# A change to a kernel

A Trainium2 kernel in Tile for eight cores. Each change is traced through the code before it is run; then its result is given, and at the end why.

## The inputs

From the reference program:

~~~python
D_MODEL = 1024
BATCH = 1
SEQ = 256
DEPTH = 2
CTX_LEN = 256
GRID_W = 64
Q_BLOCK = 128
ROPE_BASE = 10000.0
NORM_EPS = 1e-6
MLA_HEADS = 8
MLA_NOPE = 64
MLA_ROPE = 32
MLA_V = 64
Q_LORA = 256
KV_LORA = 128
MLA_WIDTH = MLA_HEADS * MLA_V
CONV_CH = 512
CONV_WIDTH = 31
DIFF_HEADS = 4
DIFF_HD = 64
DIFF_WIDTH = DIFF_HEADS * 2 * DIFF_HD
N_BRANCH = 3
IN_SPLITS = (Q_LORA, KV_LORA, MLA_ROPE, 2 * CONV_CH, DIFF_WIDTH, DIFF_WIDTH, DIFF_WIDTH, N_BRANCH * D_MODEL)
IN_COLS = Q_LORA + KV_LORA + MLA_ROPE + 2 * CONV_CH + 3 * DIFF_WIDTH + N_BRANCH * D_MODEL
N_GROUPS = 4
EXPERTS_PER_GROUP = 8
N_EXPERTS = N_GROUPS * EXPERTS_PER_GROUP
TOP_K_IN_GROUP = 2
EXPERT_FF = 256
kernel_name = 'hybrid_mla_conformer_diffattn_hmoe_block'
~~~

The reference program's inputs, by name, type and shape, before any split over the cores:

~~~text
x: bfloat16 [1, 256, 1024]
c: bfloat16 [1, 1024]
ctx: bfloat16 [1, 256, 1024]
c_ctx: bfloat16 [1024]
w_ada: bfloat16 [2, 1024, 6144]
b_ada: bfloat16 [2, 6144]
norm1_g: bfloat16 [2, 1024]
w_in: bfloat16 [2, 1024, 6048]
q_norm_g: bfloat16 [2, 256]
w_uq: bfloat16 [2, 256, 768]
kv_norm_g: bfloat16 [2, 128]
w_ukv: bfloat16 [2, 128, 1024]
conv_w: bfloat16 [2, 31, 512]
conv_b: bfloat16 [2, 512]
conv_ln_g: bfloat16 [2, 512]
conv_ln_b: bfloat16 [2, 512]
lam_q1: bfloat16 [2, 64]
lam_k1: bfloat16 [2, 64]
lam_q2: bfloat16 [2, 64]
lam_k2: bfloat16 [2, 64]
diff_subln_g: bfloat16 [2, 128]
w_o_mla: bfloat16 [2, 512, 1024]
w_o_conv: bfloat16 [2, 512, 1024]
w_o_diff: bfloat16 [2, 512, 1024]
w_out: bfloat16 [2, 1024, 1024]
norm2_g: bfloat16 [2, 1024]
w_rg: bfloat16 [2, 1024, 4]
b_rg: bfloat16 [2, 4]
w_re: bfloat16 [2, 1024, 32]
b_re: bfloat16 [2, 32]
w_gate: bfloat16 [2, 32, 1024, 256]
w_up: bfloat16 [2, 32, 1024, 256]
w_down: bfloat16 [2, 32, 256, 1024]
final_g: bfloat16 [1024]
~~~

## The kernel

This version passes the check below. Parts that the changes do not touch are left out, as marked.

~~~python
import math
import numpy as np
from concourse import mybir
import concourse.bass as bass
F32 = mybir.dt.float32
BF = mybir.dt.bfloat16
FH = mybir.dt.float16
I32 = mybir.dt.int32
ACT = mybir.ActivationFunctionType
ALU = mybir.AluOpType
AX = mybir.AxisListType
GROUPS = [list(range(8))]
EPS = 1e-6
# ... lines 14 to 26 left out
def _tables():
# ... lines 28 to 37 left out
    sind = np.concatenate([np.sin(d), -np.sin(d)], 0)
    rope_d = np.stack([cosd, sind], 1).astype(np.float32)
    rope_a = np.zeros((48, 2, 256), np.float32)
    rope_a[0:16, 0], rope_a[32:48, 0] = np.cos(a), np.cos(a)
    rope_a[0:16, 1], rope_a[32:48, 1] = np.sin(a), -np.sin(a)
    rope_k = np.zeros((8, 48, 2, 64), np.float32)
# ... lines 44 to 46 left out
    sel = np.zeros((8, 32, 4, 128), np.float16)
# ... lines 48 to 50 left out
    return rope_d, rope_a, rope_k, sel
def kernel(tc, ins, outs):
    nc = tc.nc
# ... lines 54 to 60 stand in the diff
    sel_d = nc.inline_tensor(sel_np)
    from contextlib import ExitStack
    with ExitStack() as st:
# ... lines 64 to 72 stand in the diff
                if n > 1024:
# ... lines 74 to 88 stand in the diff
                cc.wait_inc(cc.sems[0], inc, acquire=[dst])
        def a2a(dst, src, pattern):
# ... lines 91 to 139 stand in the diff
        V.tensor_copy(v64[:], tpp2[:])
        lamp = cst.tile([64, 4], F32, name="lamp")
        V.tensor_tensor(lamp[:, 0:2], v64[:, 48:50], v64[:, 50:52], op=ALU.mult)
        V.tensor_tensor(lamp[:, 2:4], v64[:, 52:54], v64[:, 54:56], op=ALU.mult)
        lps = ps([128, 4])
        T.matmul(lps[:], ones[0:64, :], lamp[:], start=True, stop=True)
        lame = cst.tile([128, 4], F32, name="lame")
        S.activation(lame[:], lps[:], ACT.Exp)
        nlam = cst.tile([128, 2], F32, name="nlam")
        V.tensor_tensor(nlam[:], lame[:, 2:4], lame[:, 0:2], op=ALU.subtract)
# ... lines 150 to 171 stand in the diff
        ropek = cst.tile([48, 2, 64], F32, name="ropek")
        selh = cst.tile([32, 4, 128], FH, name="selh")
        def load_tables():
            SY.dma_start(out=roped, in_=roped_d[:, :, :])
# ... lines 176 to 190 stand in the diff
            aps = ps([128, 6, 4])
            for j in range(6):
                for k in range(8):
                    T.matmul(aps[:, j, :], wada[l][j // 2][:, k, (j % 2) * 128 : (j % 2) * 128 + 128], cs[:, k, :, :], start=(k == 0), stop=(k == 7))
            asb = sm.tile([128, 6, 4], F32, name="asb")
            V.tensor_copy(asb[:], aps[:])
            own = sm.tile([128, 2, 6], F32, name="aown")
            for s in range(2):
                V.tensor_tensor(own[:, s, :], asb[:, :, s], asb[:, :, 2 + s], op=ALU.add)
                o = off["bada"] + l * 6
                V.tensor_tensor(own[:, s, :], own[:, s, :], vec[:, o : o + 6], op=ALU.add)
            allc = one.tile([128, 8, 12], F32, name=f"adag{l}")
            gather(allc[:], own[:].rearrange("p s j -> p (s j)"), "R p f -> S p R f")
            ada = one.tile([128, 2, 48], F32, name=f"ada{l}")
            for s in range(2):
                V.tensor_copy(ada[:, s, :].rearrange("p (r j) -> p r j", r=8), allc[:, :, s * 6 : s * 6 + 6])
            av = ada[:].rearrange("p s (q k) -> p s q k", q=6)
            res = {}
            for nm, q, g in (("1", 1, "n1"), ("2", 4, "n2")):
                sc = one.tile([128, 2, 8], F32, name=f"sc{l}{nm}")
                gv = vec[:, off[g] + 8 * l : off[g] + 8 * l + 8]
                V.scalar_tensor_tensor(sc[:], av[:, :, q, :], 1.0, bc(gv, 1, [128, 2, 8]), op0=ALU.add, op1=ALU.mult)
                res["sc" + nm] = sc[:]
            res["sh1"], res["g1"], res["sh2"], res["g2"] = (av[:, :, q, :] for q in (0, 2, 3, 5))
            return res
        def kst(ap, ns):
            return ap[:, 0:ns, :].rearrange("p s k -> p k s").unsqueeze(3).to_broadcast([128, 8, ns, 32])
        def norm_mod(xt, n, ns, sc, sh, name):
            sq = wk.tile([128, 8, n], F32, name="sq")
            S.activation(sq[:], xt, ACT.Square)
# ... lines 221 to 227 stand in the diff
            V.tensor_tensor(hv, hv, kst(sc, ns), op=ALU.mult)
            V.tensor_tensor(hv, hv, kst(sh, ns), op=ALU.add)
            return h
        def split(hi, lo, src, eng=None):
            S.copy(hi, src)
            V.tensor_tensor(lo, src, hi, op=ALU.subtract)
        W = [dict(), dict()]
        def load_proj(l):
            w = W[l]
            wi = ins["w_in"][l]
            kp = lambda ap: ap.rearrange("(k p) c -> p k c", p=128)
            w["s"] = wp.tile([128, 8, 416], BF, name="w_s")
            SY.dma_start(out=w["s"][:], in_=kp(wi[:, 0:416]))
            w["kr"] = wp.tile([128, 8, 48], BF, name="w_kr")
            PL.memset(w["kr"][:], 0.0)
            PL.tensor_copy(w["kr"][:, :, 0:16], w["s"][:, :, 384:400])
            PL.tensor_copy(w["kr"][:, :, 32:48], w["s"][:, :, 400:416])
            w["glu"] = wp.tile([128, 8, 128], BF, name="w_glu")
            SY.dma_start(out=w["glu"][:, :, 0:64], in_=kp(wi[:, bass.ds(pid * 64 + C_GLU, 64)]))
            SY.dma_start(out=w["glu"][:, :, 64:128], in_=kp(wi[:, bass.ds(pid * 64 + (C_GLU + 512), 64)]))
            w["qk"] = wp.tile([128, 8, 128], BF, name="w_qk")
            SY.dma_start(out=w["qk"][:, :, 0:64], in_=kp(wi[:, bass.ds(pid * 64 + C_DQ, 64)]))
            SY.dma_start(out=w["qk"][:, :, 64:128], in_=kp(wi[:, bass.ds(pid * 64 + C_DK, 64)]))
            w["dv"] = wp.tile([128, 8, 128], BF, name="w_dv")
            SY.dma_start(out=w["dv"][:], in_=kp(wi[:, bass.ds((pid // 2) * 128 + C_DV, 128)]))
            w["uq"] = wp.tile([128, 2, 112], BF, name="w_uq")
            PL.memset(w["uq"][:], 0.0)
            uq = ins["w_uq"][l]
            SY.dma_start(out=w["uq"][:, :, 0:80], in_=kp(uq[:, bass.ds(pid * 96, 80)]))
            SY.dma_start(out=w["uq"][:, :, 96:112], in_=kp(uq[:, bass.ds(pid * 96 + 80, 16)]))
            w["ukv"] = wp.tile([128, 128], BF, name="w_ukv")
            SY.dma_start(out=w["ukv"][:], in_=ins["w_ukv"][l][:, bass.ds(pid * 128, 128)])
            cw = wp.tile([31, 128], BF, name="w_cv")
            for i in range(2):
                SY.dma_start(out=cw[:, i * 64 : (i + 1) * 64], in_=ins["conv_w"][l][:, bass.ds(pid * 64, 64)])
            cps = ps([128, 32], BF)
            T.transpose(cps[:, 0:31], cw[:], identb[0:31, 0:31])
            cwt = wp.tile([128, 31], F32, name="cwt")
            V.tensor_copy(cwt[:], cps[:, 0:31])
            dg = wp.tile([128, 31, 128], BF, name="dg")
            for t in range(31):
                PL.tensor_scalar(dg[:, t, :], identb[:], cwt[:, t : t + 1], None, op0=ALU.mult)
# ... lines 270 to 282 stand in the diff
            w["r"] = wp.tile([128, 8, 36], F32, name="w_rf")
            PL.tensor_copy(w["r"][:], wr[:])
            br = wp.tile([1, 36], BF, name="b_r")
            SY.dma_start(out=br[:, 0:4], in_=ins["b_rg"][l : l + 1, :])
# ... lines 287 to 300 stand in the diff
        for t_ in cown:
            PL.memset(t_[:], 0.0)
        t2k = cst.tile([48, 64], F32, name="t2k")
# ... lines 304 to 310 stand in the diff
            h = norm_mod(xt, 64, 2, ada["sc1"], ada["sh1"], "h")
            hown = wk.tile([128, 2, 8, 64], FH, name="hown")
# ... lines 313 to 318 stand in the diff
                for i in range(16):
                    k, a = i // 2, i % 2
                    lw = w["s"][:, k, c * 128 : c * 128 + 128] if c < 3 else w["kr"][:, k, :]
                    T.matmul(cps[0:m, c, :], lw, hown[:, a, k, :], start=(i == 0), stop=(i == 15))
            csq = wk.tile([128, 3, 64], F32, name="csq")
            S.activation(csq[:], cps[:, 0:3, :], ACT.Square)
            ssp = ps([128, 2, 64])
# ... lines 326 to 335 stand in the diff
                rc = rr[:, 0:64] if c < 2 else rr[:, 64:128]
                V.scalar_tensor_tensor(cn[:, c, :], cps[:, c, :], vec[:, gi : gi + 1], rc, op0=ALU.mult, op1=ALU.mult)
            co = cown[l]
            split(co[:, 0, 0:3, :], co[:, 1, 0:3, :], cn[:, 0:3, :])
# ... lines 340 to 342 left out
            V.tensor_tensor(cn[0:48, 3, :], cn[0:48, 3, :], t2k[:], op=ALU.add)
            split(co[0:48, 0, 3, :], co[0:48, 1, 3, :], cn[0:48, 3, :])
            cG = g8.tile([128, 8, 2, 4, 64], FH, name="cG", tag="g8")
            gather(cG[:].rearrange("p r a k t -> p r (a k t)"), co[:].rearrange("p a k t -> p (a k t)"), "R p f -> S p R f")
            gps = ps([128, 8, 64])
            for i in range(16):
# ... lines 349 to 357 stand in the diff
            if l == 0:
                for s in range(2):
                    src = uu[:, :, 32 * s : 32 * s + 32]
                    hi = up[64 * s : 64 * s + 64, 0, 15:271].rearrange("p (r j) -> p r j", j=32)
                    lo = up[64 * s : 64 * s + 64, 1, 15:271].rearrange("p (r j) -> p r j", j=32)
                    V.tensor_copy(hi, src)
                    hi0 = hi
                    if s == 1:
                        h0 = wk.tile([64, 8, 32], FH, name="uh0")
                        V.tensor_copy(h0[:], src)
                        hi0 = h0[:]
                    V.tensor_tensor(lo, src, hi0, op=ALU.subtract)
            else:
                uhl = wk.tile([64, 2, 256], FH, name="uhl")
                src = uu[:, :, 0:32]
                hi = uhl[:, 0, :].rearrange("p (r j) -> p r j", j=32)
                lo = uhl[:, 1, :].rearrange("p (r j) -> p r j", j=32)
                V.tensor_copy(hi, src)
                V.tensor_tensor(lo, src, hi, op=ALU.subtract)
                V.tensor_copy(up[0:64, :, 15:158], uhl[:, :, 0:143])
                V.tensor_copy(up[64:128, :, 0:143], uhl[:, :, 113:256])
            vps = ps([128, 256])
            for t in range(31):
                for a in range(2):
                    T.matmul(vps[:, 0:nt], w["dg"][:, t, :], up[:, a, t : t + nt], start=(t == 0 and a == 0), stop=(t == 30 and a == 1))
# ... lines 383 to 392 stand in the diff
            for i in range(16):
                k, a = i // 2, i % 2
                T.matmul(qkps[:], w["qk"][:, k, :], hG[:, :, a, k, :], start=(i == 0), stop=(i == 15))
            dq = wk.tile([64, 2, 256], F32, name="dq")
            dk = wk.tile([64, 2, 256], F32, name="dk")
            for dst, b in ((dq, 0), (dk, 64)):
                for s in range(2):
                    if s == 1 and dst is dq and l == 1:
                        continue
                    S.copy(dst[:, s, :].rearrange("p (r j) -> p r j", j=32), qkps[b : b + 64, :, 32 * s : 32 * s + 32])
                t2 = wk.tile([64, 256], F32, name="t2d")
                V.tensor_tensor(t2[32:64, :], dst[0:32, 0, :], roped[0:32, 1, :], op=ALU.mult)
# ... lines 405 to 411 stand in the diff
                T.matmul(dvp[:], w["dv"][:, k, :], hG[:, :, a, k, :], start=(i == 0), stop=(i == 15))
            dvt = wk.tile([128, 2, 256], F32, name="dvt")
            for s in range(2):
                S.copy(dvt[:, s, :].rearrange("p (r j) -> p r j", j=32), dvp[:, :, 32 * s : 32 * s + 32])
# ... lines 416 to 422 stand in the diff
                T.matmul(qps[:], w["uq"][:, c, :], cG[:, :, a, c, :], start=(i == 0), stop=(i == 3))
            kps = ps([128, 8, 64])
            for a in range(2):
                T.matmul(kps[:], w["ukv"][:], cG[:, :, a, 2, :], start=(a == 0), stop=(a == 1))
            aq = wk.tile([112, 2, 256], F32, name="aq")
            ak = wk.tile([112, 2, 256], F32, name="ak")
            for s in range(ns):
                S.copy(aq[:, s, :].rearrange("p (r j) -> p r j", j=32), qps[:, :, 32 * s : 32 * s + 32])
            V.tensor_tensor(t2a[96:112, :], aq[64:80, 0, :], ropea[64:80, 1, :], op=ALU.mult)
            V.tensor_tensor(t2a[64:80, :], aq[96:112, 0, :], ropea[96:112, 1, :], op=ALU.mult)
            V.tensor_tensor(aq[64:112, 0, :], aq[64:112, 0, :], ropea[64:112, 0, :], op=ALU.mult)
            V.tensor_tensor(aq[64:112, 0, :], aq[64:112, 0, :], t2a[64:112, :], op=ALU.add)
            for s in range(2):
                S.copy(ak[0:64, s, :].rearrange("p (r j) -> p r j", j=32), kps[0:64, :, 32 * s : 32 * s + 32])
                V.tensor_tensor(ak[64:112, s, :].rearrange("p (r j) -> p r j", j=32), cG[0:48, :, 0, 3, 32 * s : 32 * s + 32], cG[0:48, :, 1, 3, 32 * s : 32 * s + 32], op=ALU.add)
            avt = wk.tile([128, 2, 256], F32, name="avt")
            for s in range(2):
                V.tensor_copy(avt[64:128, s, :].rearrange("p (r j) -> p r j", j=32), kps[64:128, :, 32 * s : 32 * s + 32])
# ... lines 441 to 495 stand in the diff
            cq2 = wk.tile([64, 8, To], F32, name="cq2")
            S.activation(cq2[:], cu[:], ACT.Square)
            lnp = ps([64, 2, To])
            for r in range(8):
                T.matmul(lnp[:, 0, :], ones[0:64, 0:64], cu[:, r, :], start=(r == 0), stop=(r == 7))
            for r in range(8):
                T.matmul(lnp[:, 1, :], ones[0:64, 0:64], cq2[:, r, :], start=(r == 0), stop=(r == 7))
            mean = sm.tile([64, To], F32, name="mean")
            V.tensor_scalar(mean[:], lnp[:, 0, :], 1.0 / 512, None, op0=ALU.mult)
            m2 = sm.tile([64, To], F32, name="m2")
# ... lines 506 to 530 stand in the diff
            V.scalar_tensor_tensor(dd[:], rv[:, :, 1, :], nlam[:, l : l + 1], rv[:, :, 0, :], op0=ALU.mult, op1=ALU.add)
            d2 = wk.tile([128, 4, To], F32, name="d2")
# ... lines 533 to 539 stand in the diff
            split(ob[:, 0, 8:12, :], ob[:, 1, 8:12, :], dd[:])
            put(rba[:], 4)
            yb = wk.tile([128, 8, To], F32, name="yb")
            for b, gi in ((0, 1), (1, 0), (2, 2)):
                yp = ps([128, 8, To])
                for m in range(8):
                    for i in range(8):
                        c, a = i // 2, i % 2
                        T.matmul(yp[:, m, :], w["o"][2 * b + c // 2][:, c % 2, 128 * m : 128 * m + 128], ob[:, a, 4 * b + c, :], start=(i == 0), stop=(i == 7))
                gv = rbg[:].rearrange("p r c t -> p (r c) t")[:, 8 * gi : 8 * gi + 8, :]
# ... lines 550 to 604 left out
            cbT = wk.tile([32, To], FH, name="cbT")
            V.tensor_copy(cbT[:], cbp[:])
            cbG = wk.tile([32, 8, To], FH, name="cbG")
            gather(cbG[:], cbT[:], "R p f -> S p R f")
            hid = g8.tile([128, 8, 8, To], FH, name="hid", tag="g8")
            for e in range(4):
                bp = ps([128, 8, To])
                T.matmul(bp[:], selh[:, e, :], cbG[:], start=True, stop=True)
                bcs = wk.tile([128, 8, To], F32, name="bcs")
                S.copy(bcs[:], bp[:])
                for f in range(2):
                    ap_ = ps([128, 8, To])
                    for k in range(8):
                        T.matmul(ap_[:], w["g"][e][:, k, 128 * f : 128 * f + 128], h2G[:, :, k, :], start=(k == 0), stop=(k == 7))
                    up_ = ps([128, 8, To])
# ... lines 620 to 626 stand in the diff
            rby = one.tile([128, 8, 8, To], FH, name="rby", tag="g16")
            for m in range(8):
                yp = ps([128, 8, To])
                for i in range(8):
                    T.matmul(yp[:], w["d"][i // 2][:, i % 2, 128 * m : 128 * m + 128], hid[:, i], start=(i == 0), stop=(i == 7))
                (V.tensor_copy if m % 2 else S.copy)(sby[:, :, m, :], yp[:])
            a2a(rby[:].rearrange("p r m t -> p r (m t)"), sby[:].rearrange("p r m t -> p r (m t)"), "R p S f -> S p R f")
            zp = ps([128, 8, To])
            for r in range(8):
                T.matmul(zp[:], identh[:], rby[:, r], start=(r == 0), stop=(r == 7))
            z = wk.tile([128, 8, To], F32, name="z")
            zv = z[:].rearrange("p k (s j) -> p k s j", s=ns)
            V.scalar_tensor_tensor(z[:], zp[:], 1.0 / HS, x1[:], op0=ALU.mult, op1=ALU.bypass) if False else V.tensor_scalar(z[:], zp[:], 1.0 / HS, None, op0=ALU.mult)
            V.tensor_tensor(zv, zv, kst(ada["g2"], ns), op=ALU.mult)
# ... lines 641 to 664 stand in the diff
        fo = wk.tile([32, 1024], BF, name="fo")
        for i in range(2):
            fp = ps([32, 4, 128])
            for k in range(4):
                T.transpose(fp[:, k, :], fh[:, 4 * i + k, :], ident[:])
            V.tensor_copy(fo[:, 512 * i : 512 * i + 512], fp[:].rearrange("p k d -> p (k d)"))
        fG = one.tile([32, 8, 1024], BF, name="fG", tag="g16")
        gather(fG[:], fo[:], "R p f -> S p R f")
        SY.dma_start(out=outs[0][0].rearrange("(r p) d -> p r d", p=32), in_=fG[:])
~~~

## The check

Each version is built for the chip and then run in the instruction-level simulator with its race detector on. The run must end, and the outputs must be finite and agree with the reference within bounds. A version can fail by a data race, a semaphore race, a deadlock, NaN or inf, wrong values, a read of memory that it has not written, or a refusal by the build. The simulator fills memory that was never written with NaN and refuses most reads of bytes that still belong to an earlier tile. Tile gives a tile its slot at its first write; tiles of one tag take their slots in the order in which the code first writes them, while other ready work may be reordered; a deadlock over slots is found when the kernel is built. The race detector takes semaphore waits and drains, with what follows from them, as order. Queue order serves between TensorE's matmuls and transposes, except in the row-tile case below; on another engine it does not order a compute instruction's write after an earlier compute instruction's read, whatever the distance. It also counts as data races, when nothing orders them, two engines on one PSUM bank and 32-partition quadrant, reads included; two matmuls from different row tiles of one tiling mode into one bank and quadrant; and two Pool instructions in which different Q7 cores both read or both write the same 16 partitions, the cores being counted from each operand's start partition. A wait on an engine's compute instruction covers its earlier compute instructions. Most reads of SBUF or PSUM bytes last written under another tensor's name are refused, padding included.

## Change 1, to the kernel above

~~~diff
--- before.py
+++ after.py
@@ -54,7 +54,8 @@
     V, S, T, PL, SY = nc.vector, nc.scalar, nc.tensor, nc.gpsimd, nc.sync
     pid = nc.sync.partition_id()
     rope_d_np, rope_a_np, rope_k_np, sel_np = _tables()
-    ident_d = nc.inline_tensor(np.eye(128, dtype=np.float32))
+    import ml_dtypes
+    identb_d = nc.inline_tensor(np.eye(128).astype(ml_dtypes.bfloat16))
     roped_d = nc.inline_tensor(rope_d_np)
     ropea_d = nc.inline_tensor(rope_a_np)
     ropek_d = nc.inline_tensor(rope_k_np)
@@ -64,9 +65,10 @@
         cst = st.enter_context(tc.sbuf_pool(name="cst", bufs=1))
         wp = st.enter_context(tc.sbuf_pool(name="wp", bufs=1))
         wsp = st.enter_context(tc.sbuf_pool(name="wsp", bufs=13))
-        fp_ = st.enter_context(tc.sbuf_pool(name="fp", bufs=15))
+        fp_ = st.enter_context(tc.sbuf_pool(name="fp", bufs=11))
         hp_ = st.enter_context(tc.sbuf_pool(name="hp", bufs=7))
         g8 = st.enter_context(tc.sbuf_pool(name="g8", bufs=2))
+        atp = st.enter_context(tc.sbuf_pool(name="atp", bufs=2))
         class _WK:
             def tile(self, shape, dt, name):
                 n = int(np.prod(shape[1:])) * (4 if dt == F32 else 2)
@@ -74,15 +76,25 @@
                     return fp_.tile(shape, dt, name=name, tag="f")
                 return hp_.tile(shape, dt, name=name, tag="h")
         wk = _WK()
-        def stream(shape, src):
+        def stream(shape, src, dep=None):
             t = wsp.tile(shape, BF, name="wst", tag="ws")
+            gate(t, dep)
             SY.dma_start(out=t[:], in_=src)
             return t
         one = st.enter_context(tc.sbuf_pool(name="one", bufs=1))
         sm = st.enter_context(tc.sbuf_pool(name="sm", bufs=3))
-        psp = st.enter_context(tc.psum_pool(name="psp", bufs=8))
+        psp = st.enter_context(tc.psum_pool(name="psp", bufs=4))
+        psa = st.enter_context(tc.psum_pool(name="psa", bufs=2))
         def ps(shape, dt=F32, name="ps"):
             return psp.tile(shape, dt, name=name, tag="b")
+        S.preload_act_table_set("natural_log_exp_and_others")
+        def gate(t, dep):
+            if dep is not None:
+                PL.tensor_copy(t[0:1, 0, 0:1], dep)
+        def silu_of(out, e, x):
+            V.tensor_scalar(e, e, 1.0, None, op0=ALU.add)
+            V.reciprocal(e, e)
+            V.tensor_tensor(out, x, e, op=ALU.mult)
         def gather(dst, src, pattern):
             with tc.collective(replica_groups=GROUPS, shared_outs=[dst], sems=1) as cc:
                 inc = cc.remote_dma_broadcast_einops(dst, src, remote_sem=cc.sems[0], repeat=pattern)
@@ -91,49 +103,67 @@
             with tc.collective(replica_groups=GROUPS, shared_outs=[dst], sems=1) as cc:
                 inc = cc.remote_dma_broadcast_einops(dst, src, remote_sem=cc.sems[0], rearrange=pattern)
                 cc.wait_inc(cc.sems[0], inc, acquire=[dst])
+        xrow = wk.tile([64, 1024], BF, name="xrow")
+        rows = cst.tile([128, 128], BF, name="rows")
+        rowb = cst.tile([128, 128], BF, name="rowb")
+        rows64 = cst.tile([64, 64], BF, name="rows64")
+        identb = cst.tile([128, 128], BF, name="identb")
         ident = cst.tile([128, 128], F32, name="ident")
-        SY.dma_start(out=ident[:], in_=ident_d[:, :])
-        rows = cst.tile([128, 128], BF, name="rows")
         V.memset(rows[:], 0.0)
+        V.memset(rowb[:], 0.0)
         off = {}
-        nrow = 0
-        def addrows(key, ap, n):
-            nonlocal nrow
-            off[key] = nrow
-            S.dma_start(out=rows[nrow : nrow + n, :], in_=ap)
-            nrow += n
-        addrows("c", ins["c"].rearrange("o (k p) -> (o k) p", p=128), 8)
-        addrows("cc", ins["c_ctx"].rearrange("(k p) -> k p", p=128), 8)
-        addrows("bada", ins["b_ada"].rearrange("l (k p) -> (l k) p", p=128), 12)
-        addrows("n1", ins["norm1_g"].rearrange("l (k p) -> (l k) p", p=128), 16)
-        addrows("qn", ins["q_norm_g"].rearrange("l (k p) -> (l k) p", p=128), 4)
-        addrows("kvn", ins["kv_norm_g"][:, :], 2)
-        addrows("n2", ins["norm2_g"].rearrange("l (k p) -> (l k) p", p=128), 16)
-        addrows("fin", ins["final_g"].rearrange("(k p) -> k p", p=128), 8)
-        addrows("sub", ins["diff_subln_g"][:, :], 2)
-        rows64 = cst.tile([64, 64], BF, name="rows64")
-        V.memset(rows64[:], 0.0)
-        for i, k in enumerate(("conv_b", "conv_ln_g", "conv_ln_b")):
-            S.dma_start(out=rows64[i * 16 : (i + 1) * 16, :], in_=ins[k].rearrange("l (k p) -> (l k) p", p=64))
-        for i, k in enumerate(("lam_q1", "lam_k1", "lam_q2", "lam_k2")):
-            S.dma_start(out=rows64[48 + 2 * i : 50 + 2 * i, :], in_=ins[k][:, :])
-        xrow = wk.tile([64, 1024], BF, name="xrow")
+        def addrows(eng, tile, key, ap, at, n, base=0):
+            off[key] = base + at
+            eng.dma_start(out=tile[at : at + n, :], in_=ap)
+        addrows(SY, rows, "c", ins["c"].rearrange("o (k p) -> (o k) p", p=128), 0, 8)
+        addrows(S, rows, "cc", ins["c_ctx"].rearrange("(k p) -> k p", p=128), 8, 8)
+        SY.dma_start(out=identb[:], in_=identb_d[:, :])
+        addrows(S, rows, "bada", ins["b_ada"].rearrange("l (k p) -> (l k) p", p=128), 16, 12)
+        addrows(S, rows, "n1", ins["norm1_g"].rearrange("l (k p) -> (l k) p", p=128), 28, 16)
+        wada = {}
+        def load_ada(l, dep=None):
+            wada[l] = [stream([128, 8, 256], ins["w_ada"][l][:, 256 * i : 256 * i + 256].rearrange("(k p) c -> p k c", p=128), dep) for i in range(3)]
+        load_ada(0)
         SY.dma_start(out=xrow[0:32, :], in_=ins["x"][0])
         SY.dma_start(out=xrow[32:64, :], in_=ins["ctx"][0])
-        wada = {}
-        def load_ada(l):
-            wada[l] = [stream([128, 8, 256], ins["w_ada"][l][:, 256 * i : 256 * i + 256].rearrange("(k p) c -> p k c", p=128)) for i in range(3)]
-        load_ada(0)
+        addrows(PL, rowb, "qn", ins["q_norm_g"].rearrange("l (k p) -> (l k) p", p=128), 0, 4, 128)
+        addrows(PL, rowb, "kvn", ins["kv_norm_g"][:, :], 4, 2, 128)
+        addrows(PL, rowb, "n2", ins["norm2_g"].rearrange("l (k p) -> (l k) p", p=128), 6, 16, 128)
+        addrows(PL, rowb, "fin", ins["final_g"].rearrange("(k p) -> k p", p=128), 22, 8, 128)
+        addrows(PL, rowb, "sub", ins["diff_subln_g"][:, :], 30, 2, 128)
+        for i, k in enumerate(("conv_b", "conv_ln_g", "conv_ln_b")):
+            PL.dma_start(out=rows64[i * 16 : (i + 1) * 16, :], in_=ins[k].rearrange("l (k p) -> (l k) p", p=64))
+        for i, k in enumerate(("lam_q1", "lam_k1", "lam_q2", "lam_k2")):
+            PL.dma_start(out=rows64[48 + 2 * i : 50 + 2 * i, :], in_=ins[k][:, :])
         identh = cst.tile([128, 128], FH, name="identh")
-        V.tensor_copy(identh[:], ident[:])
-        identb = cst.tile([128, 128], BF, name="identb")
-        V.tensor_copy(identb[:], ident[:])
+        V.tensor_copy(identh[:], identb[:])
+        V.tensor_copy(ident[:], identb[:])
         ones = cst.tile([128, 128], F32, name="ones")
         V.memset(ones[:], 1.0)
+        eps = cst.tile([128, 1], F32, name="eps")
+        V.memset(eps[:], EPS)
+        vec = cst.tile([128, 256], F32, name="vec")
         tpp = ps([128, 128], BF)
         T.transpose(tpp[:], rows[:], identb[:])
-        vec = cst.tile([128, 128], F32, name="vec")
-        V.tensor_copy(vec[:], tpp[:])
+        V.tensor_copy(vec[:, 0:128], tpp[:])
+        cc_in = vec[:, off["c"] : off["c"] + 16]
+        cth = cst.tile([128, 16], F32, name="cth")
+        S.activation(cth[:], cc_in, ACT.Exp, scale=-1.0)
+        silu_of(cth[:], cth[:], cc_in)
+        cs = cst.tile([128, 8, 2, 2], FH, name="cs")
+        chi = cs[:, :, 0, :].rearrange("p k s -> p s k")
+        clo = cs[:, :, 1, :].rearrange("p k s -> p s k")
+        cv = cth[:].rearrange("p (s k) -> p s k", s=2)
+        V.tensor_copy(chi, cv)
+        V.tensor_tensor(clo, cv, chi, op=ALU.subtract)
+        xps = ps([128, 8, 64], BF)
+        for k in range(8):
+            T.transpose(xps[:, k, :], xrow[:, k * 128 : (k + 1) * 128], identb[0:64, 0:64])
+        xT = cst.tile([128, 8, 64], F32, name="xT")
+        V.tensor_copy(xT[:], xps[:])
+        tppb = ps([128, 128], BF)
+        T.transpose(tppb[:], rowb[:], identb[:])
+        V.tensor_copy(vec[:, 128:256], tppb[:])
         tpp2 = ps([64, 64], BF)
         T.transpose(tpp2[:], rows64[:], identb[0:64, 0:64])
         v64 = cst.tile([64, 64], F32, name="v64")
@@ -150,22 +180,6 @@
         lam_init = [0.8 - 0.6 * math.exp(-0.3 * l) for l in range(2)]
         for l in range(2):
             V.tensor_scalar(nlam[:, l : l + 1], nlam[:, l : l + 1], -lam_init[l], None, op0=ALU.add)
-        xps = ps([128, 8, 64], BF)
-        for k in range(8):
-            T.transpose(xps[:, k, :], xrow[:, k * 128 : (k + 1) * 128], identb[0:64, 0:64])
-        xT = cst.tile([128, 8, 64], F32, name="xT")
-        V.tensor_copy(xT[:], xps[:])
-        cc_in = vec[:, off["c"] : off["c"] + 16]
-        cth = cst.tile([128, 16], F32, name="cth")
-        S.activation(cth[:], cc_in, ACT.Tanh, scale=0.5)
-        V.scalar_tensor_tensor(cth[:], cth[:], 1.0, cc_in, op0=ALU.add, op1=ALU.mult)
-        V.tensor_scalar(cth[:], cth[:], 0.5, None, op0=ALU.mult)
-        cs = cst.tile([128, 8, 2, 2], FH, name="cs")
-        chi = cs[:, :, 0, :].rearrange("p k s -> p s k")
-        clo = cs[:, :, 1, :].rearrange("p k s -> p s k")
-        cv = cth[:].rearrange("p (s k) -> p s k", s=2)
-        V.tensor_copy(chi, cv)
-        V.tensor_tensor(clo, cv, chi, op=ALU.subtract)
         ropet = cst.tile([112, 2, 256], F32, name="ropet")
         roped = ropet[0:64]
         ropea = ropet
@@ -176,15 +190,10 @@
             SY.dma_start(out=ropea[64:112], in_=ropea_d[:, :, :])
             SY.dma_start(out=ropek[:], in_=ropek_d[bass.ds(pid, 1)].rearrange("o p a t -> (o p) a t"))
             SY.dma_start(out=selh[:], in_=sel_d[bass.ds(pid, 1)].rearrange("o p a t -> (o p) a t"))
-        def rsqrt(ss, P, n, cols):
-            v = sm.tile([P, cols], F32, name="rv")
-            V.tensor_scalar(v[:], ss, 1.0 / n, EPS, op0=ALU.mult, op1=ALU.add)
-            return newton(v, P, cols)
-        def newton(v, P, cols):
-            y = sm.tile([P, cols], F32, name="ry")
-            S.activation(y[:], v[:], ACT.Ln)
-            S.activation(y[:], y[:], ACT.Exp, scale=-0.5)
-            return y
+        def rsqrt(out, ss, n):
+            P = ss.shape[0]
+            S.activation(out, ss, ACT.Ln, scale=1.0 / n, bias=eps[0:P])
+            S.activation(out, out, ACT.Exp, scale=-0.5)
         def bc(ap, axis, shape):
             return ap.unsqueeze(axis).to_broadcast(shape)
         def ada_layer(l):
@@ -221,7 +230,8 @@
             sps = ps([128, n])
             for k in range(8):
                 T.matmul(sps[:], ones[:], sq[:, k, :], start=(k == 0), stop=(k == 7))
-            r = rsqrt(sps[:], 128, 1024, n)
+            r = sm.tile([128, n], F32, name="rn")
+            rsqrt(r[:], sps[:], 1024)
             h = wk.tile([128, 8, n], F32, name="h")
             V.tensor_tensor(h[:], xt, bc(r[:], 1, [128, 8, n]), op=ALU.mult)
             hv = h[:].rearrange("p k (s j) -> p k s j", s=ns)
@@ -270,13 +280,13 @@
             w["dg"] = dg
             w["gt"] = wp.tile([128, 8, 384], BF, name="w_gt")
             SY.dma_start(out=w["gt"][:], in_=kp(wi[:, bass.ds(pid * 384 + C_G, 384)]))
-        def load_tail(l):
+        def load_tail(l, dep=None):
             w = W[l]
             w["o"] = []
             for k in ("w_o_conv", "w_o_mla", "w_o_diff"):
                 for i in range(2):
-                    w["o"].append(stream([128, 2, 1024], ins[k][l][256 * i : 256 * i + 256].rearrange("(k p) c -> p k c", p=128)))
-            w["out"] = [stream([128, 2, 1024], ins["w_out"][l][256 * i : 256 * i + 256].rearrange("(k p) c -> p k c", p=128)) for i in range(4)]
+                    w["o"].append(stream([128, 2, 1024], ins[k][l][256 * i : 256 * i + 256].rearrange("(k p) c -> p k c", p=128), dep))
+            w["out"] = [stream([128, 2, 1024], ins["w_out"][l][256 * i : 256 * i + 256].rearrange("(k p) c -> p k c", p=128), dep) for i in range(4)]
             wr = wp.tile([128, 8, 36], BF, name="w_r")
             SY.dma_start(out=wr[:, :, 0:4], in_=ins["w_rg"][l].rearrange("(k p) c -> p k c", p=128))
             SY.dma_start(out=wr[:, :, 4:36], in_=ins["w_re"][l].rearrange("(k p) c -> p k c", p=128))
@@ -287,14 +297,14 @@
             SY.dma_start(out=br[:, 4:36], in_=ins["b_re"][l : l + 1, :])
             w["br"] = wp.tile([1, 36], F32, name="b_rf")
             PL.tensor_copy(w["br"][:], br[:])
-        def load_moe(l):
+        def load_moe(l, dep=None):
             w = W[l]
             w["g"], w["u"], w["d"] = [], [], []
             for e in range(4):
-                w["g"].append(stream([128, 8, 256], ins["w_gate"][l, e].rearrange("(k p) c -> p k c", p=128)))
-                w["u"].append(stream([128, 8, 256], ins["w_up"][l, e].rearrange("(k p) c -> p k c", p=128)))
+                w["g"].append(stream([128, 8, 256], ins["w_gate"][l, e].rearrange("(k p) c -> p k c", p=128), dep))
+                w["u"].append(stream([128, 8, 256], ins["w_up"][l, e].rearrange("(k p) c -> p k c", p=128), dep))
             for e in range(4):
-                w["d"].append(stream([128, 2, 1024], ins["w_down"][l, e].rearrange("(k p) c -> p k c", p=128)))
+                w["d"].append(stream([128, 2, 1024], ins["w_down"][l, e].rearrange("(k p) c -> p k c", p=128), dep))
         krown = cst.tile([128, 2, 4, 64], FH, name="cown0")
         krown1 = cst.tile([128, 2, 4, 64], FH, name="cown1")
         cown = [krown, krown1]
@@ -304,7 +314,7 @@
         V.memset(t2k[:], 0.0)
         t2a = cst.tile([112, 256], F32, name="t2a")
         V.memset(t2a[:], 0.0)
-        def layer(l, xt, ada):
+        def layer(l, xt, ada, after_h, hook):
             ns = 2 if l == 0 else 1
             To = 32 * ns
             w = W[l]
@@ -313,6 +323,7 @@
             split(hown[:, 0], hown[:, 1], h[:])
             hG = one.tile([128, 8, 2, 8, 64], FH, name="hG", tag="g16")
             gather(hG[:].rearrange("p r a k t -> p r (a k t)"), hown[:].rearrange("p a k t -> p (a k t)"), "R p f -> S p R f")
+            after_h(hG[0:1, 0, 0, 0, 0:1])
             cps = ps([128, 4, 64])
             for c in range(4):
                 m = 128 if c < 3 else 48
@@ -326,10 +337,9 @@
             T.matmul(ssp[:, 0, :], ones[:], csq[:, 0, :], start=True, stop=False)
             T.matmul(ssp[:, 0, :], ones[:], csq[:, 1, :], start=False, stop=True)
             T.matmul(ssp[:, 1, :], ones[:], csq[:, 2, :], start=True, stop=True)
-            vv = sm.tile([128, 128], F32, name="rv2")
-            V.tensor_scalar(vv[:, 0:64], ssp[:, 0, :], 1.0 / 256, EPS, op0=ALU.mult, op1=ALU.add)
-            V.tensor_scalar(vv[:, 64:128], ssp[:, 1, :], 1.0 / 128, EPS, op0=ALU.mult, op1=ALU.add)
-            rr = newton(vv, 128, 128)
+            rr = sm.tile([128, 128], F32, name="rr")
+            rsqrt(rr[:, 0:64], ssp[:, 0, :], 256)
+            rsqrt(rr[:, 64:128], ssp[:, 1, :], 128)
             cn = wk.tile([128, 4, 64], F32, name="cn")
             for c in range(3):
                 gi = off["qn"] + 2 * l + c if c < 2 else off["kvn"] + l
@@ -349,9 +359,9 @@
                 k, a = i // 2, i % 2
                 T.matmul(gps[:], w["glu"][:, k, :], hG[:, :, a, k, :], start=(i == 0), stop=(i == 15))
             sg = wk.tile([64, 8, 64], F32, name="sg")
-            S.activation(sg[:], gps[64:128], ACT.Tanh, scale=0.5)
+            S.activation(sg[:], gps[64:128], ACT.Exp, scale=-1.0)
             uu = wk.tile([64, 8, 64], F32, name="uu")
-            V.scalar_tensor_tensor(uu[:], sg[:], 1.0, gps[0:64], op0=ALU.add, op1=ALU.mult)
+            silu_of(uu[:], sg[:], gps[0:64])
             up = one.tile([128, 2, 286], FH, name="upad")
             V.memset(up[:], 0.0)
             nt = 256 if l == 0 else 128
@@ -383,10 +393,10 @@
             sbc = one.tile([64, 8, To], F32, name="sbc")
             if l == 0:
                 for s in range(2):
-                    S.activation(sbc[:, :, 32 * s : 32 * s + 32], vps[64 * s : 64 * s + 64, :].rearrange("p (r j) -> p r j", j=32), ACT.Copy, scale=0.5)
+                    S.activation(sbc[:, :, 32 * s : 32 * s + 32], vps[64 * s : 64 * s + 64, :].rearrange("p (r j) -> p r j", j=32), ACT.Copy)
             else:
                 for s in range(2):
-                    S.activation(sbc[:, 4 * s : 4 * s + 4, :], vps[64 * s : 64 * s + 64, 0:128].rearrange("p (r j) -> p r j", j=32), ACT.Copy, scale=0.5)
+                    S.activation(sbc[:, 4 * s : 4 * s + 4, :], vps[64 * s : 64 * s + 64, 0:128].rearrange("p (r j) -> p r j", j=32), ACT.Copy)
             rbc = one.tile([64, 8, To], F32, name="rbc")
             a2a(rbc[:], sbc[:], "R p S f -> S p R f")
             qkps = ps([128, 8, 64])
@@ -405,7 +415,7 @@
                 V.tensor_tensor(t2[0:32, :], dst[32:64, 0, :], roped[32:64, 1, :], op=ALU.mult)
                 V.tensor_tensor(dst[:, 0, :], dst[:, 0, :], roped[:, 0, :], op=ALU.mult)
                 V.tensor_tensor(dst[:, 0, :], dst[:, 0, :], t2[:], op=ALU.add)
-            dv = wk.tile([128, 4, 2, 128], FH, name="dv")
+            dv = wk.tile([128, 4, 128], F32, name="dv")
             dvp = ps([128, 8, 64])
             for i in range(16):
                 k, a = i // 2, i % 2
@@ -416,7 +426,7 @@
             dvps = ps([128, 4, 128])
             for kt in range(4):
                 T.transpose(dvps[:, kt, :], dvt[:].rearrange("p s t -> p (s t)")[:, 128 * kt : 128 * kt + 128], ident[:])
-            split(dv[:, :, 0, :], dv[:, :, 1, :], dvps[:])
+            V.tensor_copy(dv[:], dvps[:])
             qps = ps([112, 8, 64])
             for i in range(4):
                 c, a = i // 2, i % 2
@@ -441,55 +451,72 @@
             avps = ps([128, 4, 64])
             for kt in range(4):
                 T.transpose(avps[:, kt, :], avt[64:128].rearrange("p s t -> p (s t)")[:, 128 * kt : 128 * kt + 128], ident[64:128, 64:128])
-            av = wk.tile([128, 4, 2, 64], FH, name="av")
-            split(av[:, :, 0, :], av[:, :, 1, :], avps[:])
-            def attend(q, k, v, d, scale, s, dst):
-                for i in range(2):
-                    k0 = 0 if s == 0 else 256
-                    nk = 512 - k0
-                    kts = list(range(k0 // 128, 4))
-                    sp = ps([128, 512])
-                    T.matmul(sp[:, 0:nk], q[:, s, 128 * i : 128 * i + 128], k[:].rearrange("p s t -> p (s t)")[:, k0:512], start=True, stop=True)
-                    mx = sm.tile([128, 1], F32, name="mx")
-                    V.tensor_reduce(mx[:], sp[:, 0:nk], axis=AX.X, op=ALU.max)
-                    V.tensor_scalar(mx[:], mx[:], -scale, None, op0=ALU.mult)
-                    pr = wk.tile([128, 512], FH, name="pr")
-                    rs = sm.tile([128, 1], F32, name="rs")
-                    S.activation(pr[:, 0:nk], sp[:, 0:nk], ACT.Exp, bias=mx[:], scale=scale, accum_out=rs[:])
-                    V.reciprocal(rs[:], rs[:])
-                    dgm = wk.tile([128, 128], FH, name="dgm")
-                    V.tensor_scalar(dgm[:], identh[:], rs[:], None, op0=ALU.mult)
-                    tp = ps([128, 4, 128])
-                    for n, kt in enumerate(kts):
-                        T.matmul(tp[:, n, :], pr[:, 128 * n : 128 * n + 128], dgm[:], start=True, stop=True)
-                    pt = wk.tile([128, 4, 128], FH, name="pt")
-                    nn = len(kts)
-                    S.copy(pt[:, 0:nn, :], tp[:, 0:nn, :])
-                    op = ps([d, 128])
-                    for n, kt in enumerate(kts):
-                        for a in range(2):
-                            T.matmul(op[:], v[:, kt, a, :], pt[:, n, :], start=(n == 0 and a == 0), stop=(n == nn - 1 and a == 1))
-                    V.tensor_copy(dst[:, 4 * i : 4 * i + 4, 32 * s : 32 * s + 32], op[:].rearrange("p (r j) -> p r j", j=32))
+            av = wk.tile([128, 4, 64], F32, name="av")
+            V.tensor_copy(av[:], avps[:])
+            def scores(q, k, scale, s, i):
+                k0 = 0 if s == 0 else 256
+                nk = 512 - k0
+                sp = psa.tile([128, 512], F32, name="sp", tag="sp")
+                T.matmul(sp[:, 0:nk], q[:, s, 128 * i : 128 * i + 128], k[:].rearrange("p s t -> p (s t)")[:, k0:512], start=True, stop=True)
+                mx = sm.tile([128, 1], F32, name="mx")
+                V.tensor_reduce(mx[:], sp[:, 0:nk], axis=AX.X, op=ALU.max)
+                V.tensor_scalar(mx[:], mx[:], -scale, None, op0=ALU.mult)
+                pr = atp.tile([128, 512], F32, name="pr")
+                rs = sm.tile([128, 1], F32, name="rs")
+                S.activation(pr[:, 0:nk], sp[:, 0:nk], ACT.Exp, bias=mx[:], scale=scale, accum_out=rs[:])
+                V.reciprocal(rs[:], rs[:])
+                dgm = atp.tile([128, 128], F32, name="dgm")
+                V.tensor_scalar(dgm[:], ident[:], rs[:], None, op0=ALU.mult)
+                return pr, dgm
+            def mix(pr, dgm, v, d, s, i, dst):
+                kts = list(range(0 if s == 0 else 2, 4))
+                nn = len(kts)
+                tp = psa.tile([128, 4, 128], F32, name="tp", tag="tp")
+                for n in range(nn):
+                    T.matmul(tp[:, n, :], pr[:, 128 * n : 128 * n + 128], dgm[:], start=True, stop=True)
+                pt = atp.tile([128, 4, 128], F32, name="pt")
+                (S.copy if i else V.tensor_copy)(pt[:, 0:nn, :], tp[:, 0:nn, :])
+                op = ps([d, 128])
+                for n, kt in enumerate(kts):
+                    T.matmul(op[:], v[:, kt, :], pt[:, n, :], start=(n == 0), stop=(n == nn - 1))
+                V.tensor_copy(dst[:, 4 * i : 4 * i + 4, 32 * s : 32 * s + 32], op[:].rearrange("p (r j) -> p r j", j=32))
             sbd = one.tile([128, 8, To], F32, name="sbd")
             sba = one.tile([64, 8, To], F32, name="sba")
             rbd = one.tile([128, 8, To], F32, name="rbd")
             rba = one.tile([64, 8, To], F32, name="rba")
+            jobs = []
             for s in range(ns):
-                attend(dq, dk, dv, 128, 0.125, s, sbd)
-            a2a(rbd[:], sbd[:], "R p S f -> S p R f")
+                for i in range(2):
+                    jobs.append((dq, dk, dv, 128, 0.125, s, i, sbd))
             for s in range(ns):
-                attend(aq, ak, av, 64, 1.0 / math.sqrt(96), s, sba)
-            a2a(rba[:], sba[:], "R p S f -> S p R f")
-            sbg = one.tile([128, 8, 3, To], FH, name="sbg")
-            rbg = one.tile([128, 8, 3, To], FH, name="rbg")
+                for i in range(2):
+                    jobs.append((aq, ak, av, 64, 1.0 / math.sqrt(96), s, i, sba))
+            pend = []
+            def flush():
+                (q, k, v, d, scale, s, i, dst), pr, dgm = pend.pop(0)
+                mix(pr, dgm, v, d, s, i, dst)
+                if s == ns - 1 and i == 1:
+                    a2a(rbd[:] if d == 128 else rba[:], dst[:], "R p S f -> S p R f")
+            for jb in jobs:
+                q, k, v, d, scale, s, i, dst = jb
+                pr, dgm = scores(q, k, scale, s, i)
+                pend.append((jb, pr, dgm))
+                if len(pend) > 1:
+                    flush()
+            flush()
+            sbg = one.tile([128, 8, 3, To], F32, name="sbg")
+            rbg = one.tile([128, 8, 3, To], F32, name="rbg")
             for c in range(3):
                 gp = ps([128, 8, To])
-                for k in range(8):
-                    T.matmul(gp[:], w["gt"][:, k, 128 * c : 128 * c + 128], hG[:, :, 0, k, 0:To], start=(k == 0), stop=(k == 7))
-                gt = wk.tile([128, 8, To], F32, name="gt")
-                S.activation(gt[:], gp[:], ACT.Tanh, scale=0.5)
-                V.tensor_scalar(sbg[:, :, c, :], gt[:], 0.5, 0.5, op0=ALU.mult, op1=ALU.add)
+                np_ = 2 if l == 0 else 1
+                for i in range(8 * np_):
+                    k, a = i // np_, i % np_
+                    T.matmul(gp[:], w["gt"][:, k, 128 * c : 128 * c + 128], hG[:, :, a, k, 0:To], start=(i == 0), stop=(i == 8 * np_ - 1))
+                S.activation(sbg[:, :, c, :], gp[:], ACT.Exp, scale=-1.0)
+                V.tensor_scalar(sbg[:, :, c, :], sbg[:, :, c, :], 1.0, None, op0=ALU.add)
+                V.reciprocal(sbg[:, :, c, :], sbg[:, :, c, :])
             a2a(rbg[:].rearrange("p r c t -> p r (c t)"), sbg[:].rearrange("p r c t -> p r (c t)"), "R p S f -> S p R f")
+            hook()
             bcv = lambda i: v64[:, 16 * i + 8 * l : 16 * i + 8 * l + 8].unsqueeze(2).to_broadcast([64, 8, To])
             cu = wk.tile([64, 8, To], F32, name="cu")
             V.tensor_tensor(cu[:], rbc[:], bcv(0), op=ALU.add)
@@ -506,25 +533,25 @@
             V.tensor_tensor(m2[:], mean[:], mean[:], op=ALU.mult)
             var = sm.tile([64, To], F32, name="var")
             V.scalar_tensor_tensor(var[:], lnp[:, 1, :], 1.0 / 512, m2[:], op0=ALU.mult, op1=ALU.subtract)
-            V.tensor_scalar(var[:], var[:], 0.0, EPS, op0=ALU.max, op1=ALU.add)
-            rl = newton(var, 64, To)
+            V.tensor_scalar(var[:], var[:], 0.0, None, op0=ALU.max)
+            rl = sm.tile([64, To], F32, name="rl")
+            rsqrt(rl[:], var[:], 1)
             V.tensor_tensor(cu[:], cu[:], bc(mean[:], 1, [64, 8, To]), op=ALU.subtract)
             V.tensor_tensor(cu[:], cu[:], bc(rl[:], 1, [64, 8, To]), op=ALU.mult)
             V.tensor_tensor(cu[:], cu[:], bcv(1), op=ALU.mult)
             V.tensor_tensor(cu[:], cu[:], bcv(2), op=ALU.add)
             ct = wk.tile([64, 8, To], F32, name="ct")
-            S.activation(ct[:], cu[:], ACT.Tanh, scale=0.5)
-            V.scalar_tensor_tensor(ct[:], ct[:], 1.0, cu[:], op0=ALU.add, op1=ALU.mult)
-            V.tensor_scalar(ct[:], ct[:], 0.5, None, op0=ALU.mult)
+            S.activation(ct[:], cu[:], ACT.Exp, scale=-1.0)
+            silu_of(ct[:], ct[:], cu[:])
             ob = one.tile([128, 2, 12, To], FH, name="ob")
             def put(src, c0):
                 hi0 = wk.tile([64, 8, To], FH, name="phi")
-                lo0 = wk.tile([64, 8, To], FH, name="plo")
-                split(hi0[:], lo0[:], src)
-                for a, t in ((0, hi0), (1, lo0)):
-                    tv = t[:].rearrange("p (c b) t -> p c b t", b=2)
-                    for b in range(2):
-                        V.tensor_copy(ob[64 * b : 64 * b + 64, a, c0 : c0 + 4, :], tv[:, :, b, :])
+                V.tensor_copy(hi0[:], src)
+                for b in range(2):
+                    sv = src.rearrange("p (c b) t -> p c b t", b=2)[:, :, b, :]
+                    hv = hi0[:].rearrange("p (c b) t -> p c b t", b=2)[:, :, b, :]
+                    S.copy(ob[64 * b : 64 * b + 64, 0, c0 : c0 + 4, :], sv)
+                    V.tensor_tensor(ob[64 * b : 64 * b + 64, 1, c0 : c0 + 4, :], sv, hv, op=ALU.subtract)
             put(ct[:], 0)
             dd = wk.tile([128, 4, To], F32, name="dd")
             rv = rbd[:].rearrange("p (h m) t -> p h m t", m=2)
@@ -533,7 +560,8 @@
             S.activation(d2[:], dd[:], ACT.Square)
             dps = ps([128, 4 * To])
             T.matmul(dps[:], ones[:], d2[:].rearrange("p h t -> p (h t)"), start=True, stop=True)
-            rd = rsqrt(dps[:], 128, 128, 4 * To)
+            rd = wk.tile([128, 4 * To], F32, name="rd")
+            rsqrt(rd[:], dps[:], 128)
             sg_ = sm.tile([128, 1], F32, name="subg")
             V.tensor_scalar(sg_[:], vec[:, off["sub"] + l : off["sub"] + l + 1], 1.0 - lam_init[l], None, op0=ALU.mult)
             V.scalar_tensor_tensor(dd[:], dd[:], sg_[:], rd[:].rearrange("p (h t) -> p h t", h=4), op0=ALU.mult, op1=ALU.mult)
@@ -620,7 +648,8 @@
                     for k in range(8):
                         T.matmul(up_[:], w["u"][e][:, k, 128 * f : 128 * f + 128], h2G[:, :, k, :], start=(k == 0), stop=(k == 7))
                     sl = wk.tile([128, 8, To], F32, name="sl")
-                    S.activation(sl[:], ap_[:], ACT.Silu)
+                    S.activation(sl[:], ap_[:], ACT.Exp, scale=-1.0)
+                    silu_of(sl[:], sl[:], ap_[:])
                     V.tensor_tensor(sl[:], sl[:], up_[:], op=ALU.mult)
                     V.tensor_tensor(hid[:, 2 * e + f], sl[:], bcs[:], op=ALU.mult)
             sby = g8.tile([128, 8, 8, To], FH, name="sby", tag="g8")
@@ -641,24 +670,29 @@
             x2 = one.tile([128, 8, To], F32, name=f"x2_{l}")
             V.tensor_tensor(x2[:], z[:], x1[:], op=ALU.add)
             return x2
+        ada0 = ada_layer(0)
+        load_proj(0)
         load_tables()
-        load_proj(0)
-        ada0 = ada_layer(0)
-        load_tail(0)
-        load_moe(0)
-        load_ada(1)
-        x2 = layer(0, xT[:], ada0)
+        def after_h0(dep):
+            load_tail(0, dep)
+            load_moe(0, dep)
+            load_ada(1, dep)
+        ada1 = []
+        def hook0():
+            load_proj(1)
+        x2 = layer(0, xT[:], ada0, after_h0, hook0)
         ada1 = ada_layer(1)
-        load_proj(1)
-        load_tail(1)
-        load_moe(1)
-        x4 = layer(1, x2[:], ada1)
+        def after_h1(dep):
+            load_tail(1, dep)
+            load_moe(1, dep)
+        x4 = layer(1, x2[:], ada1, after_h1, lambda: None)
         sq = wk.tile([128, 8, 32], F32, name="sq")
         S.activation(sq[:], x4[:], ACT.Square)
         sps = ps([128, 32])
         for k in range(8):
             T.matmul(sps[:], ones[:], sq[:, k, :], start=(k == 0), stop=(k == 7))
-        r = rsqrt(sps[:], 128, 1024, 32)
+        r = sm.tile([128, 32], F32, name="rn")
+        rsqrt(r[:], sps[:], 1024)
         fh = wk.tile([128, 8, 32], F32, name="fh")
         V.tensor_tensor(fh[:], x4[:], bc(r[:], 1, [128, 8, 32]), op=ALU.mult)
         V.tensor_tensor(fh[:], fh[:], vec[:, off["fin"] : off["fin"] + 8].unsqueeze(2).to_broadcast([128, 8, 32]), op=ALU.mult)
~~~

### Trace

**Step 1. The diff, hunk by hunk.**
- Constants: `ident_d` goes, bf16 `identb_d` comes.
- Pools: `fp` 15→11 slots, new `atp` (2). PSUM becomes `psp` 4 banks plus `psa` 2 slots under tags `sp` and `tp`. `stream` takes `dep`.
- Helpers: table preload, `gate` on Pool, `silu_of`.
- Setup: `rows`, new `rowb`, `rows64`, DMAs spread over SP, ACT and Pool; `vec` becomes 256 columns; `xT` and `cs` move earlier.
- `rsqrt` becomes two activations with an `eps` bias tile; `newton` goes.
- `load_tail` and `load_moe` take `dep`.
- `layer` takes `after_h` and `hook`. Tanh sigmoids become Exp; the 0.5 scale on `sbc` goes.
- `dv`, `av`, `pr`, `dgm`, `pt` become F32; attention splits into `scores`/`mix` with a `pend` list; `sbg`/`rbg` become F32.
- Conv norm, `put` and `rd` are rewritten; expert Silu becomes Exp.
- The driver calls loads through callbacks.

**Step 2. Identity.** `SY.dma_start(out=identb[:], in_=identb_d[:, :])` is bf16 to bf16, so no cast on a HWDGE queue. `ident` and `identh` are then VectorE copies of it. Zeros and ones are exact in all three dtypes.

**Step 3. PSUM count.** A `psp` tile needs one bank, so 4. `sp` is 512 fp32 = 2048 bytes, one bank; `tp` is 4·128 fp32, also one. That is 4 + 2 + 2 = 8, the whole of PSUM. For tag `b`, do five tiles ever have to live together? `cps` and `ssp` overlap; `qps` and `kps` overlap; in an expert trip `ap_` and `up_` do. None of the printed stretches needs more than four.

**Step 4. Gated streams.** `gate` writes `t[0:1, 0, 0:1]`, shape [1,1], from `hG[0:1, 0, 0, 0, 0:1]`, also [1,1], fp16 in SBUF, legal for GpSimd. The DMA then overwrites that element, a WAW that Tile tracks. Slots of `ws`: ada 0 takes 3, tail 0 takes 10, which makes 13. Moe 0's first three take ada 0's slots, already consumed before layer 0. The fourth waits for `w["o"][0]`, used in the `yp` loop later in the layer. Does that hold up the path to `yp`? Only other `ws` tiles come behind it in the tag's order, and other ready work may pass it. Ada 1 follows the same way. No slot cycle shows.

**Step 5. `rows`.** Both `rows` and `rowb` get `V.memset(..., 0.0)` over 128 rows. DMAs to `rows` fill 0–7, 8–15, 16–27, 28–43; zeros remain in 44–127. `rowb` is filled at 0–3, 4–5, 6–21, 22–29, 30–31, with offsets from 128. `vec[:, 128:256]` matches. `cc_in` takes columns 0 to 15, c then c_ctx. Both transposes read fully written tiles.

**Step 6. `rows64`.** The removed lines were `rows64 = cst.tile([64, 64], BF, name="rows64")` with `V.memset(rows64[:], 0.0)`. The new block keeps the tile line, but its memsets are only of `rows` and `rowb`. Who writes all 64 partitions?
- The conv loop: `rows64[i * 16 : (i + 1) * 16, :]`, i = 0: 0–15, i = 1: 16–31, i = 2: 32–47. Each source is 2 layers × 512/64 = 16 rows.
- The lambda loop: `rows64[48 + 2 * i : 50 + 2 * i, :]`, i = 0: 48–49, i = 1: 50–51, i = 2: 52–53, i = 3: 54–55.

The last row written is 55. Partitions 56–63, 64 bf16 each, have no writer left. The reader is unchanged: `T.transpose(tpp2[:], rows64[:], identb[0:64, 0:64])` takes all 64 partitions. `cst` has one buffer and its tile has its own bytes, so nothing else could have filled them. Tile orders the transpose after the DMAs, but none of them covers these rows. The read reaches NaN-filled memory on every schedule.

Does it matter that columns 56–63 of `v64` are never used? `bcv` reads to column 47 and `lamp` to 55. Yet `V.tensor_copy(v64[:], tpp2[:])` copies all 64 columns, so the unwritten data is moved twice. The Trainium skill's TensorE page describes the transpose as a matmul of the data with identity; if the simulator multiplies, NaN·0 spreads to every column, hence to `nlam` and the conv parameters. Either way the unwritten bytes are read first.

**Step 7. `rsqrt`.** `S.activation(out, ss, ACT.Ln, scale=1.0 / n, bias=eps[0:P])`: `eps` is memset over 128 partitions before use, and the bias is [P,1]. For `var`, n = 1 and the clamp at 0 remains, so Ln sees at least 1e-6. `rr[:, 0:64]` and `rr[:, 64:128]` cover what `rc` reads.

**Step 8. Exp sigmoids.** `silu_of` forms x / (1 + exp(-x)). For GLU, `uu` is now gps[0:64]·sigmoid without the doubling that 0.5 on `sbc` undid, so dropping that scale agrees. Exp would overflow only for an input below about -88, which normalised activations have no evident reason to reach.

**Step 9. Attention.** Jobs in layer 0: 8, in layer 1: 4. Trip 0 writes `pr`0; trip 1 writes `pr`1 then mixes 0; trip 2 takes `pr`0's slot after its matmuls. The last `flush()` mixes the remaining job. For s = 0, `kts` is 0–3; for s = 1 it is 2–3 with nk = 256, so n = 0, 1 stay inside the written part of `pr`. The a2a for `sbd` fires after s = ns−1, i = 1, when both halves have been copied.

**Step 10. `load_proj(1)` in the hook.** It overwrites `wp` tiles after the last printed layer 0 use, that of `w["gt"]`. Tile holds the slot until those matmuls finish.

**Step 11. Space.** Printed tiles, in bytes: fp 22528, hp 7168, ws 53248, g8 16384, g16 16384, atp 9216, wp 30720, the rest of `one` 33664, cst 12672, sm 6144. The sum is 208128 against about 212,800 usable (about 208 KiB). The tiles of lines 550–604 are not shown, so whether the roughly 4,700 bytes left suffice cannot be settled here.

**Step 12. Weighing.** The certain fault on every schedule is the transpose of `rows64` with partitions 56–63 unwritten, early in setup. It could be reported as NaN instead, since that is what those bytes hold. A build refusal for space is possible but rests on unseen lines. The forecast is a read of memory never written.

Verdict before the run: it reads memory that it has not written, or goes out of bounds (chance of passing: 5 in 100).

### Result

The version produced NaN or inf.

~~~text
concourse.bass_interp.WorkerFailure: Worker process crashed during simulation: 1 (exit code 1), 2 (exit code 1), 3 (exit code 1), 4 (exit code 1), 5 (exit code 1), 6 (exit code 1), 7 (exit code 1), 8 (exit code 1)
Worker 1 raised bass_rust.NonfiniteError: ps_201 has 512 nan elements, 12.5%
(The other workers' errors are in this exception's `raised`, and on stderr.)
~~~

## Trying a fix

Step 6 found it: 512 NaN elements at 12.5% give 4096, the size of `tpp2` (64 × 64), and 8 unwritten rows of `rows64` times 64 make 512. So `ps_201` is `tpp2`, with NaN in columns 56–63 only. The dropped memset of `rows64` must return.

~~~diff
--- before.py
+++ after.py
@@ -112,4 +112,5 @@
         V.memset(rows[:], 0.0)
         V.memset(rowb[:], 0.0)
+        V.memset(rows64[:], 0.0)
         off = {}
         def addrows(eng, tile, key, ap, at, n, base=0):
~~~

The memset covers all 64 partitions before the seven DMAs, and Tile orders those writes, so the transpose reads zeros in rows 56–63. No space is added, and the build already passed, so slots and space are settled. The run stopped in setup, however: the gated streams, the collectives with their new buffers, the exponentials and the left-out lines have not been simulated, and a race or an infinity there could still show. Chance of passing: 77 in 100.

The patched version passed the check.

The run confirms the cause and, with the one line back, everything that the forecast left open in the simulator; the patched version was not run on a chip. The patch cures the fault: rows 56–63 now have a writer. It gives up nothing of the change beyond making the seven DMAs into `rows64` wait for the memset, as they did before. `rows` and `rowb` are cleared already, so no other place needs it.

## Why change 1 failed

The rule comes from the check's description: memory that was never written holds NaN, so every row that a transpose reads needs a writer if a later instruction reads the columns it becomes, as `V.tensor_copy(v64[:], tpp2[:])` does here, even where nothing uses those columns afterwards. Before the change, `V.memset(rows64[:], 0.0)` stood ahead of the row DMAs and protected the rows that they leave out.

On a chip (not run) those columns would hold stale data that no printed line consumes, so only the checker objects.

The trace in hindsight. Step 6 decided the case, and its tally of the rows holds.

Step 12 is off in how the fault is met: "The forecast is a read of memory never written". The run reported NaN instead, the alternative that the step itself mentioned.

The result settles step 6's doubt: the count of NaN elements fills eight columns and no more, so NaN did not spread. It also settles step 11's: 208128 bytes recounts, leaving about 4,700, and the build produced a program, so the space held despite lines 550–604 being left out. Step 8's remark on overflow rested on a guess about magnitudes; the patched version passed with finite, agreeing outputs. The other counts, 8 and 4 jobs, 13 stream slots and 8 banks, recount.

To carry over. When a setup block that fills a tile by row DMAs is reordered, add up the rows still written and compare them with the rows the transpose reads, checking each dropped memset tile by tile.
